# A change to a kernel

A Trainium2 kernel in raw Bass. Each change is traced through the code before it is run; then its result is given, and at the end why.

## The inputs

From the reference program:

~~~python
D_MODEL = 1024
BATCH = 1
SEQ = 256
DEPTH = 2
N_MIXERS = 2
N_A = (DEPTH + 1) // 2
N_B = DEPTH // 2
EPS = 1e-6
A_HEADS = 4
A_DQK = D_MODEL // 8
A_DV = D_MODEL // 4
A_CHUNK = 64
A_TOK = 2 * A_HEADS * A_DQK + 2 * A_HEADS * A_DV + 2 * A_HEADS
B_HEADS = 16
B_KV_HEADS = 2
B_GROUP = B_HEADS // B_KV_HEADS
B_HD = D_MODEL // 16
B_WINDOW = 128
B_BLOCK = 128
B_TOK = (B_HEADS + 2 * B_KV_HEADS) * B_HD
ROT_DIM = B_HD // 4
ROPE_THETA = 500000.0
N_MEM = 256
M_HEADS = 4
M_HD = D_MODEL // 8
M_Q = M_HEADS * M_HD
A_IN = A_TOK + M_Q
B_IN = B_TOK + M_Q
A_OUT = A_HEADS * A_DV + M_Q
B_OUT = B_HEADS * B_HD + M_Q
D_FF = 256 * ((8 * D_MODEL // 3 + 255) // 256)
DEPTH_2 = 1
CHUNK = 64
SSD_EXPAND = 2
SSD_INNER = SSD_EXPAND * D_MODEL
SSD_HEAD_DIM = 64
SSD_HEADS = SSD_INNER // SSD_HEAD_DIM
SSD_GROUPS = 4
SSD_HPG = SSD_HEADS // SSD_GROUPS
SSD_STATE = 128
SSD_CONV = 4
SSD_XBC = SSD_INNER + 2 * SSD_GROUPS * SSD_STATE
SCONV_DIM = D_MODEL
SCONV_K = 3
def setup_inputs(seed=0):
    out = dict(first_inputs(seed))
    for name, value in second_inputs(seed + 1).items():
        if name != "x":
            out[name + "_2"] = value
    return out
def setup_inputs(seed=0):
    import zlib
    import numpy as np
    out = dict(_drawn_inputs(seed))
    spreads = {}
    factors = {'mem_norm_g': 8.0,
     'ffn2_norm_g': 2.892,
     'xa_q_norm_g': 8.0,
     'xa_k_norm_g': 8.0,
     'a_h_norm_g': 3.782,
     'b_q_norm_g': 8.0,
     'b_k_norm_g': 8.0,
     'b_sinks': 200.0,
     'ssd_conv_b_2': 30.692,
     'norm_mix_w_2': 3.495,
     'd_skip_2': 57.0,
     'ssd_norm_w_2': 41.845,
     'norm_ffn_w_2': 5.353}
    for name, (base, spread) in spreads.items():
        noise = np.random.default_rng([zlib.crc32(name.encode()), seed]).standard_normal(out[name].shape)
        drawn = base * np.exp(spread * noise) if base else spread * noise
        out[name] = __import__('jax').numpy.asarray(drawn.astype(out[name].dtype))
    for name, factor in factors.items():
        out[name] = (out[name] * factor).astype(out[name].dtype)
    return out
~~~

## The kernel

This version passes the check below. Parts that the changes do not touch are left out, as marked.

~~~python
from contextlib import ExitStack
import concourse.bass as bass
import numpy as np
from concourse import mybir
F32 = mybir.dt.float32
F32R = mybir.dt.float32r
I32 = mybir.dt.int32
U16 = mybir.dt.uint16
ALU = mybir.AluOpType
ACT = mybir.ActivationFunctionType
AXX = mybir.AxisListType.X
P = 128
T = 256
D = 1024
# ... lines 15 to 17 left out
RING = 3
UNIT = 2048
EPS = 1e-6
NEG = -1e30
A_HD, M_HD, B_HD = 128, 128, 64
# ... lines 23 to 26 left out
SETS = {"lnexp": "natural_log_exp_and_others", "silu": "silu_and_others", "exp": "exp_and_others"}
# ... lines 28 to 35 left out
    def at(self, step):
        return self.known[step] if self.known else 1
def plan_units():
    first, opens = {}, []
    def add(name, pattern):
# ... lines 41 to 47 stand in the diff
    add("ffn1", ffn)
    add("ffn2", ffn)
    add("mixb", "g" * 7)
    add("mixb_out", "d" * (A_OUT // 256))
    add("ffn3", ffn)
    add("dt", "g")
    add("bc", "gggg")
# ... lines 55 to 65 left out
def build(nc, a, out, known=None):
    U, OPENS = plan_units()
# ... lines 68 to 70 left out
    vec, act_, pe_, pool_, root_ = (counts[e] for e in ("vec", "act", "pe", "pool", "root"))
    with ExitStack() as ctx:
        def sb(name, shape, dt=F32):
            return ctx.enter_context(nc.sbuf_tensor(name, shape, dt))
        def sem(name):
            return ctx.enter_context(nc.semaphore(name))
        w_raw = sb("w_raw", [P, RING, UNIT])
        w_hi = sb("w_hi", [P, RING, UNIT], F32R)
        w_lo = sb("w_lo", [P, RING, UNIT], F32R)
        x = sb("x", [P, 2, D])
        xg_hi = sb("xg_hi", [P, DT, T], F32R)
        xg_lo = sb("xg_lo", [P, DT, T], F32R)
        y_hi = sb("y_hi", [P, 16, T], F32R)
        y_lo = sb("y_lo", [P, 16, T], F32R)
# ... lines 85 to 90 stand in the diff
        cols = sb("cols", [P, 3, P])
        mask = sb("mask", [P, 384])
        band = sb("band", [P, 1536])
        window = band[:, 0:384]
        block_ones, rotate, swap = (band[:, 896 + k * P:1024 + k * P] for k in range(3))
        pair_rows = sb("pair_rows", [P, 2])
        head_rows = sb("head_rows", [P, 4, 4])
# ... lines 98 to 103 left out
        small = sb("small", [P, 64])
        mem_k = sb("mem_k", [P, 4, T])
        mem_v = sb("mem_v", [P, 2, 512])
        scr = sb("scr", [P, 14336])
        ps = ctx.enter_context(nc.psum_tensor("ps", [P, 8, 512], F32))
        STAT = 7
        def KB(at, size):
            return scr[:, int(at * 256):int((at + size) * 256)]
        def tiles(ap, n=T):
            return ap.rearrange("p (k t) -> p k t", t=n)
        rows, early = tiles(KB(12, 1.5), P), KB(13.5, 0.5)[0:24]
        pos = KB(39, 1).bitcast(I32)
        sq_out = tiles(KB(0, 8), D)
        gate_s, h_s = tiles(KB(8, 2)), tiles(KB(10, 2))
        h_words = KB(16, 2).bitcast(U16).rearrange("p (w b c) -> p w b c", w=2, b=4)
        h_sent = KB(16, 2).bitcast(U16)
# ... lines 120 to 125 stand in the diff
        w_split = sem("w_split")
        w_used = sem("w_used")
# ... lines 128 to 131 left out
        piece_landed = {(u, j): sem(f"piece_landed{u}{j}") for u, n in ((0, 4), (1, 2)) for j in range(n)}
# ... lines 133 to 137 left out
        turned = sem("turned")
        fin_loaded = sem("fin_loaded")
        x_new = sem("x_new")
        xh_ready, xl_ready = sem("xh_ready"), sem("xl_ready")
        squared, stat_done = sem("squared"), sem("stat_done")
        rs_vec, rs_act = sem("rs_vec"), sem("rs_act")
# ... lines 144 to 152 stand in the diff
        def row_src(w, r, c):
            v = w[bass.ds(r, 512), :].rearrange("(k p) c -> p k c", p=P)[:, :, bass.ds(c, 512)]
            return v[:, 0:2], v[:, 2:4]
        def d_src(w, r):
            v = w[bass.ds(r, 256), :].rearrange("(k p) c -> p k c", p=P)
            return v[:, 0:1], v[:, 1:2]
        FFNS = [(a["ffn1_w_in"][0], a["ffn1_w_in"][0], FF, a["ffn1_w_out"][0]), (a["ffn2_w_in"][0], a["ffn2_w_in"][0], FF, a["ffn2_w_out"][0]),
                (a["ffn1_w_in"][1], a["ffn1_w_in"][1], FF, a["ffn1_w_out"][1]), (a["ffn2_w_in"][1], a["ffn2_w_in"][1], FF, a["ffn2_w_out"][1]),
                (a["w_gate_2"][0], a["w_up_2"][0], 0, a["w_down_2"][0])]
        def gu_src(f, half, i):
            gate, up, at, _ = FFNS[f]
# ... lines 164 to 195 left out
        def col(name, k=0):
            tile, at = GAIN[name]
            return cols[:, tile, at + k:at + k + 1]
        PHASES = [("mem", "mem", None), ("ffn0", "ffn0", None), ("mixa", "mix0", 0.5), ("ffn1", "ffn1", 1.0),
# ... lines 200 to 206 stand in the diff
        FINAL = ((0, 0, 512), (0, 512, 512), (1, 0, 512), (1, 512, 256), (1, 768, 256))
        fin_sum, fin_b, fin_v, fin_y, fin_t = (small[:, 8 * k:8 * k + 8] for k in range(5))
        def quarters(n):
            return QUARTERS if n < len(PHASES) - 1 else ((0, 0), (0, 1), (1, 0), (1, 1))
        def quarter(tt, half):
            return ps[:, 2 * half + tt, :]
        def turn_bank(n, k):
            name = PHASES[n][0]
            if n < 2:
                return k // 2
            if name.startswith("ffn"):
# ... lines 218 to 223 stand in the diff
        nth = {int(p[0][3:]): k for k, p in enumerate(q for q in PHASES if q[0].startswith("ffn"))}
        a_q, a_k = tiles(KB(0, 4)), tiles(KB(4, 4))
        a_nm, a_v = tiles(KB(8, 4)), tiles(KB(16, 8), D)
# ... lines 227 to 314 left out
        def bank(u):
            return 4 + u % RING
        def wide(ap, n=2):
            return ap.unsqueeze(1).broadcast_to([ap.shape[0], n, ap.shape[1]])
        A_rows = nc.dram_tensor("ssd_decay_rows", (32, T), F32).ap()
        a_spread = nc.dram_tensor("mixer_rows", (2, 4, T), F32).ap()
        block = ctx.enter_context(nc.Block())
        def mem_quarter(eng, q):
# ... lines 323 to 331 stand in the diff
                if isinstance(i, int) and u + 6 * i >= NU:
                    return
                if u >= RING:
                    sp.wait_ge(w_split, u - RING + 1 + 6 * i)
                raw = w_raw[:, u % RING, :]
                width = UNIT // len(src)
                for j, part in enumerate(src):
                    if split_cols:
                        dst = raw.rearrange("p (k c) -> p k c", k=4)[:, :, 256 * j:256 * j + 256]
                    else:
                        dst = raw[:, width * j:width * j + width].rearrange("p (k c) -> p k c", k=part.shape[1])
                    sp.dma_start(dst, part).then_inc(piece_landed[u, j] if u < 2 else w_landed[u % RING], 16)
            def ffn(f):
# ... lines 345 to 348 left out
                def turn_back(i):
                    sp.wait_ge(ffn_cut, 2 * ((NI - 1) * nth[f] + i) + 2)
                    sp.dma_start_transpose(out=h_back, in_=h_sent).then_inc(ffn_back, 16)
# ... lines 352 to 354 left out
                for i in range(1, NI):
# ... lines 356 to 358 left out
                    if f == 4 and i == 2:
                        sp.dma_start(fin_gain, a["final_norm_w_2"].partition_broadcast(P)).then_inc(fin_loaded, 16)
                load(u + 3 * NI - 1, down_src(f, NI - 1))
            def small_inputs():
                sp.wait_ge(pool_done, pool_.at("rows 0"))
                for at, ap, n, tile in vec_rows[2:]:
                    w = ap.shape[1]
                    for c in range(0, P, w):
                        sp.dma_start(rows[at:at + n, tile, c:c + w], ap).then_inc(loaded, 16)
                for j in range(2):
                    sp.dma_start(gate_bias[:, j:j + 1], a["a_gate_b"][0][4 * j:4 * j + 4].unsqueeze(1)).then_inc(loaded, 16)
                for dst, src in ((dt_bias, a["dt_bias_2"]), (a_log, a["a_log_2"])):
                    sp.dma_start(dst, src[0].unsqueeze(1)).then_inc(loaded, 16)
                for dst, src in ((sinks[:, :], a["b_sinks"]), (d_all, a["d_skip_2"]), (pos, a["positions"])):
                    sp.dma_start(dst, src[0].partition_broadcast(P)).then_inc(loaded, 16)
                sp.dma_start(inv_freq[:, :], a["inv_freq"]).then_inc(loaded, 16)
# ... lines 375 to 388 stand in the diff
                    sp.wait_ge(vec_done, vec.at(step))
                    sp.dma_start(a_spread[k], a_rows[0:4, row]).then_inc(a_stored, 16)
                    sp.wait_ge(a_stored, 16 * k + 16)
                    sp.dma_start(dst, a_spread[k].partition_broadcast(P)).then_inc(landed, 16)
                for j, c in enumerate((A_GATES, 0, 256, 512, 768)):
                    load(u + j, g_src(w, c))
# ... lines 395 to 408 left out
            def ssd():
                w = a["w_in_2"][0]
                load(U["dt"], g_src(w, SSD_DT))
                def decay_rows(j):
                    if j == 0:
                        sp.wait_ge(rows_stored, 16)
# ... lines 415 to 458 left out
        def _(pool):
# ... lines 460 to 498 left out
            def ssd():
# ... lines 500 to 512 left out
            def ffn(f):
# ... lines 514 to 534 left out
        def _(act):
            roots = [0]
            def round_(u, i=0):
                if isinstance(i, int) and u + 6 * i >= NU:
                    return
                act.wait_ge(w_landed[u % RING], 32 * (u // RING + (u % RING == 2)) + 64 * i)
                if u >= RING:
                    act.wait_ge(w_used, u - RING + 1 + 6 * i)
                act.activation(w_hi[:, u % RING, :], w_raw[:, u % RING, :], ACT.Copy).then_inc(w_rounded, 1)
            def round_piece(u, j, n):
                act.wait_ge(piece_landed[u, j], 16)
                c = slice(UNIT // n * j, UNIT // n * (j + 1))
                done = act.activation(w_hi[:, u, c], w_raw[:, u, c], ACT.Copy)
                if j == n - 1:
                    done.then_inc(w_rounded, 1)
                else:
                    done.then_inc(act_done, act_(f"M round {u} {j}"))
            def evacuated(u, i=0):
                act.wait_ge(drained[u % RING], fills[u] + 2 * i)
# ... lines 554 to 566 left out
            def round_halves(u):
                act.wait_ge(w_landed[u % RING], 32 * (u // RING + (u % RING == 2)))
                act.wait_ge(w_used, u - RING + 1)
                act.activation(w_hi[:, u % RING, 0:1024], w_raw[:, u % RING, 0:1024], ACT.Copy).then_inc(act_done, act_("S round half"))
                act.activation(w_hi[:, u % RING, 1024:], w_raw[:, u % RING, 1024:], ACT.Copy).then_inc(w_rounded, 1)
# ... lines 572 to 581 left out
            def root(y, v, load=True):
                k = roots[0]
                roots[0] += 1
                if load:
                    act.preload_act_table_set(SETS["lnexp"])
                act.wait_ge(rs_vec, 4 * k + 1)
                act.activation(y, v, ACT.Ln).then_inc(rs_act, 1)
                act.wait_ge(rs_act, 2 * k + 1)
                act.activation(y, y, ACT.Exp, scale=-0.5).then_inc(rs_act, 1)
            def ffn(f, n, gain):
                u = U[f"ffn{f}"]
                if f:
                    norm(n, gain, u)
# ... lines 595 to 604 stand in the diff
                def silu(g, i, tt, it=0):
                    if tt == 0:
                        act.wait_ge(ffn_gu, NI * nth[f] + i + 1)
                    else:
                        act.wait_ge(w_used, g + 2 + 6 * it)
                    act.activation(gate_s[:, tt], ps[:, 4 + tt, 0:256], ACT.Silu, scale=rcol[:, tt:tt + 1]).then_inc(ffn_silu, 1)
                def hidden_high(i, p):
                    act.wait_ge(ffn_joined, (NI - 1) * nth[f] + i + 1)
                    act.activation(y_hi[:, 2 * p:2 * p + 2], h_t, ACT.Copy).then_inc(ffn_hh, 1)
                def step(g, i, p, it=0, last=False):
# ... lines 615 to 617 left out
                    for tt in range(2):
                        silu(g, i, tt, it)
                    round_(g + 4, it)
                    if last:
                        act.wait_ge(ffn_ht, nth[f] + 1)
                        act.activation(y_hi[:, 2 * p:2 * p + 2], tiles(ps[:, 6, :]), ACT.Copy).then_inc(ffn_hh, 1)
                silu(u, 0, 0)
# ... lines 625 to 633 stand in the diff
                    for j in range(2):
                        act.activation(rope[:, j], rope[:, j], ACT.Sin).then_inc(act_done, act_(f"rope {j}"))
                for i in range(3, NI):
                    step(u + 3 * i - 1, i, i % 2, last=i == NI - 1)
# ... lines 638 to 659 stand in the diff
                round_(u + 5)
            def query_squares(tag, u, xq, xsq, layer):
                for j in range(2):
                    evacuated(u + j)
                    q = xq[:, 2 * j:2 * j + 2]
                    act.activation(xsq[:, 2 * j:2 * j + 2], q, ACT.Square).then_inc(act_done, act_(f"{tag} xsq {j}"))
                    act.activation(q, q, ACT.Identity, scale=gain_qk[:, layer:layer + 1]).then_inc(act_done, act_(f"{tag} xq {j}"))
# ... lines 667 to 673 left out
            def mem_turned(tag, pt, base):
                for h in range(4):
                    act.wait_ge(pe_done, pe_.at(f"{tag} m pT {h}"))
                    act.activation(pt[:, 2 * h:2 * h + 2], tiles(ps[:, base + h, :]),
                                   ACT.Copy).then_inc(act_done, act_(f"{tag} m pT {h}"))
            def mem_high(tag, base):
                act.wait_ge(pe_done, pe_.at(f"{tag} m o"))
                act.activation(y_hi[:, 8:12], tiles(ps[:, base:base + 2, :].rearrange("p a b -> p (a b)")),
                               ACT.Copy).then_inc(act_done, act_(f"{tag} m hi"))
            def mixa(n, gain):
# ... lines 684 to 704 left out
                def value_columns(g):
                    for tt in range(2):
                        act.wait_ge(w_used, u + 7 + 2 * g)
                        act.activation(a_v[:, tt, 512 * g:512 * g + 512], ps[:, value_bank(g, tt), :], ACT.Identity,
                                       scale=rcol[:, tt:tt + 1]).then_inc(act_done, act_(f"A v {g} {tt}"))
# ... lines 710 to 727 left out
                def tanh(j):
                    evacuated(u + 11 + j)
                    act.activation(a_o[:, 2 * j:2 * j + 2], a_o[:, 2 * j:2 * j + 2], ACT.Tanh,
                                   scale=0.5).then_inc(act_done, act_(f"A tanh {j}"))
# ... lines 732 to 824 left out
            def ssd(n, gain):
# ... lines 826 to 905 left out
                for j in range(4):
# ... lines 907 to 913 left out
                    for t in range(2):
                        act.activation(tiles(sc_v[:, q])[:, t], tiles(sc_prod[:, q])[:, t], ACT.Identity,
                                       scale=col("sconv_w2", 2 * j + t)).then_inc(act_done, act_(f"S stap {j} {t}"))
                conv_high(3)
                def merged_high(g):
                    for i in range(2):
                        act.wait_ge(pe_done, pe_.at(f"S mT {g}"))
                        act.activation(xg_hi[:, 4 * g + 2 * i:4 * g + 2 * i + 2], tiles(ps[:, B_BANK[g][i], :]), ACT.Copy).then_inc(act_done, act_(f"S mhi {2 * g + i}"))
# ... lines 922 to 928 left out
            def branch_gate(name, g):
                for tt in range(2):
                    act.wait_ge(w_used, U[name] + 2 * g + 2)
                    act.wait_ge(pool_done, pool_.at("S zsq 3" if name == "ga" else "S zsq 7"))
                    act.wait_ge(vec_done, vec.at("S r half"))
                    act.activation(s_gate[name, tt][:, 512 * g:512 * g + 512], ps[:, gate_bank(g, tt), :], ACT.Tanh,
                                   scale=r_half[:, tt:tt + 1]).then_inc(act_done, act_(f"S {name} {g} {tt}"))
            def z_square(i):
                act.wait_ge(vec_done, vec.at(f"S yz {i}"))
                act.activation(s_z[i], s_x[:, 2 * i:2 * i + 2], ACT.Square).then_inc(act_done, act_(f"S zsq {i}"))
            def high_tiles(ks):
# ... lines 940 to 948 stand in the diff
                if name.startswith("ffn"):
                    ffn(int(name[3:]), n, gain)
                elif name != "final":
                    {"mem": mem, "mixa": mixa, "mixb": mixb, "ssd": ssd}[name](n, gain)
            n = norm_of["final"][0]
            act.preload_act_table_set(SETS["lnexp"])
            def sum_square(k):
                tt, c, w = FINAL[k]
                act.wait_ge(x_new, 4 * (n - 2) + k + 1)
                act.activation(sq_out[:, tt, c:c + w], x[:, tt, c:c + w], ACT.Square, accum_out=fin_sum[:, k:k + 1]).then_inc(act_done, act_(f"F sq {k}"))
            def seed(tt, k):
                act.wait_ge(vec_done, vec.at(f"F b {tt}"))
                act.wait_ge(act_done, act_.at(f"F sq {k}"))
                act.activation(fin_y[:, tt:tt + 1], fin_sum[:, k:k + 1], ACT.Ln, scale=1.0 / D, bias=fin_b[:, tt:tt + 1]).then_inc(act_done, act_(f"F ln {tt}"))
                act.wait_ge(act_done, act_.at(f"F ln {tt}"))
                act.activation(fin_y[:, tt:tt + 1], fin_y[:, tt:tt + 1], ACT.Exp, scale=-0.5).then_inc(act_done, act_(f"F y {tt}"))
            def output(tt):
                act.wait_ge(vec_done, vec.at(f"F r {tt}"))
                act.wait_ge(vec_done, vec.at(f"x gain {tt}"))
                act.activation(yout[:, tt, 0:512], x_gain[:, tt, 0:512], ACT.Identity, scale=rcol[:, tt:tt + 1]).then_inc(act_done, act_(f"out {tt} 0"))
# ... lines 969 to 979 left out
        def _(dve):
# ... lines 981 to 995 left out
            def split_piece(u, j, n):
                if j == n - 1:
                    dve.wait_ge(w_rounded, u + 1)
                else:
                    dve.wait_ge(act_done, act_.at(f"M round {u} {j}"))
                c = slice(UNIT // n * j, UNIT // n * (j + 1))
                done = dve.tensor_tensor(w_lo[:, u, c], w_raw[:, u, c], w_hi[:, u, c].bitcast(F32), ALU.subtract)
                if j == n - 1:
                    done.then_inc(w_split, 1)
                else:
                    done.then_inc(vec_done, vec(f"M split {u} {j}"))
# ... lines 1007 to 1013 left out
            def add(n, factor, u, j):
                tt, h = quarters(n)[j]
                xc = x[:, tt, 512 * h:512 * h + 512]
                if j < 3:
                    dve.wait_ge(acc_ready, 3 * (n - 2) + j + 1)
                else:
                    dve.wait_ge(w_used, u)
                dve.scalar_tensor_tensor(out=xc, in0=quarter(tt, h), scalar=factor, in1=xc,
                                         op0=ALU.mult, op1=ALU.add).then_inc(x_new, 1)
# ... lines 1023 to 1033 left out
            def root(*args, **kw):
                for _ in root_steps(*args, **kw):
                    pass
            def root_steps(result, stat, v, y, t, scale, eps=EPS, name=None):
                k = roots[0]
                roots[0] += 1
                if name:
                    root_.found[name] = 4 * k + 1
                dve.tensor_scalar(v, stat, scale, eps, ALU.mult, ALU.add).then_inc(rs_vec, 1)
                yield
                dve.wait_ge(rs_act, 2 * k + 2)
                dve.tensor_tensor(t, y, y, ALU.mult).then_inc(rs_vec, 1)
                yield
                dve.wait_ge(rs_vec, 4 * k + 2)
                dve.scalar_tensor_tensor(out=t, in0=t, scalar=-0.5, in1=v, op0=ALU.mult,
                                         op1=ALU.mult).then_inc(rs_vec, 1)
                yield
                dve.wait_ge(rs_vec, 4 * k + 3)
                dve.scalar_tensor_tensor(out=result, in0=t, scalar=1.5, in1=y, op0=ALU.add,
                                         op1=ALU.mult).then_inc(rs_vec, 1)
                dve.wait_ge(rs_vec, 4 * k + 4)
            def token_root(n):
                dve.wait_ge(squared, 2 * n + 2)
                root(rcol, ssq[:, 0:2], rn_v, rn_y, rn_t, 1.0 / D, name=f"norm {n}")
            def token_row(n):
                token_root(n)
                row_copy(n)
            def row_copy(n):
                dve.wait_ge(stat_done, MIXES.index(PHASES[n][0]) + 1)
                dve.tensor_copy(rstd[:, :], ps[:, STAT, 0:T]).then_inc(vec_done, vec(f"rstd {n}"))
                dve.wait_ge(vec_done, vec.at(f"rstd {n}"))
            def evac(dst, u, i=0, scale=1.0, r=None, at=None):
                dve.wait_ge(w_used, u + 1 + 6 * i)
                dve.scalar_tensor_tensor(out=dst, in0=tiles(ps[:, bank(u) if at is None else at, :]), scalar=scale, in1=wide(rstd[:, :] if r is None else r),
                                         op0=ALU.mult, op1=ALU.mult).then_inc(drained[u % RING], 1)
            def ffn(f, n, gain, factor):
# ... lines 1070 to 1074 left out
                token_root(n)
# ... lines 1076 to 1078 left out
                        dve.scalar_tensor_tensor(out=h_s[:, tt], in0=ps[:, 4 + tt, 256:512], scalar=rcol[:, tt:tt + 1], in1=gate_s[:, tt],
                                                 op0=ALU.mult, op1=ALU.mult).then_inc(ffn_h, 1)
                def hidden_low(i, p, h=None):
# ... lines 1082 to 1088 stand in the diff
                    if more:
                        next(extra, None)
                    split(g + 3, it)
                    product(i)
                    if more:
                        next(extra, None)
# ... lines 1095 to 1097 left out
                    if more:
                        next(extra, None)
                product(0)
# ... lines 1101 to 1107 stand in the diff
                    dve.wait_ge(vec_done, vec.at("cols"))
                    gains()
                step(u + 5, 2, 0, more=True)
                for _ in extra:
                    pass
                bodies = (NI - 3) // 2
                with dve.Fori(0, bodies - 1) as b:
                    step(u + 8, 2 * b + 3, 1, b)
                    step(u + 11, 2 * b + 4, 0, b)
                step(u + 8 + 6 * (bodies - 1), NI - 2, 1)
# ... lines 1118 to 1150 stand in the diff
                                             in1=col(f"xa_k{l}"), op0=ALU.mult, op1=ALU.mult).then_inc(vec_done, vec(f"gain_qk {l}"))
                dve.tensor_scalar(gain_b[:, 0:1], col("b_q"), B_HD ** -0.5, None, ALU.mult).then_inc(vec_done, vec("gain_b"))
# ... lines 1153 to 1156 left out
            def rope_angles():
# ... lines 1158 to 1306 left out
            def mixb(n, gain, factor):
# ... lines 1308 to 1346 left out
                        dve.tensor_tensor(b_s[:, h % 8], ps[:, BANK["S", h], 0:384], window[:, :], ALU.add).then_inc(vec_done, vec(f"B s {h}"))
# ... lines 1348 to 1372 left out
                def shifts(b):
                    m, neg, _, sk, _ = (b_stat[:, k, 4 * b:4 * b + 4] for k in range(5))
# ... lines 1375 to 1383 left out
                def probs(b):
                    _, _, den, sk, inv = (b_stat[:, k, 4 * b:4 * b + 4] for k in range(5))
# ... lines 1386 to 1455 left out
            def ssd(n, gain, factor):
# ... lines 1457 to 1495 left out
                def times_dt(j):
# ... lines 1497 to 1499 left out
                    for tt in range(2):
                        dst = s_xdt[:, tt, 256 * (j % 2):256 * (j % 2) + 256].rearrange("p (h e) -> p h e", e=64)
# ... lines 1502 to 1735 left out
        def _(pe):
            def block_passes(dst, wsl, w_at, xh, xl, start, stop, inc=None):
                s = wsl
                hi, lo = w_hi[:, s, w_at:w_at + P], w_lo[:, s, w_at:w_at + P]
                pe.matmul(dst, hi, xh, start=start, stop=False, skip_group_check=True)
                pe.matmul(dst, hi, xl, start=False, stop=False, skip_group_check=True)
                last = pe.matmul(dst, lo, xh, start=False, stop=stop, skip_group_check=True)
                return last
            def row_passes(dst, xh, xl, s, at, start, stop, width=512):
                hi, lo = w_hi[:, s, at:at + width], w_lo[:, s, at:at + width]
                pe.matmul(dst, xh, hi, start=start, stop=False, skip_group_check=True)
                pe.matmul(dst, xh, lo, start=False, stop=False, skip_group_check=True)
                return pe.matmul(dst, xl, hi, start=False, stop=stop, skip_group_check=True)
            def g_unit(u, i=0, X=None, kt0=0, offs=(0, P), into=None, norm=None, opens=True, ready=None):
# ... lines 1750 to 1757 left out
                for n, off, k in order:
# ... lines 1759 to 1761 left out
                    if norm is not None and n == 0:
# ... lines 1763 to 1765 left out
                        pe.wait_ge(xl_ready, 8 * norm + k + 1)
# ... lines 1767 to 1770 left out
                last.then_inc(w_used, 1)
            def norm_pair(u, norm):
                for v in (u, u + 1):
                    pe.wait_ge(drained[v % RING], fills[v] - 1)
                for h in range(2):
                    for v, offs in ((u, (0,)), (u + 1, (0, P))):
                        if (v, h) == (u + 1, 0):
                            pe.wait_ge(vec_done, vec.at("S split half"))
                        else:
                            pe.wait_ge(w_split, v + 1)
                        for n, off in enumerate(offs):
                            for k in range(4 * h, 4 * h + 4):
                                pe.wait_ge(xl_ready, 8 * norm + k + 1)
                                last = block_passes(ps[:, bank(v), n * T:n * T + T], v % RING, k * 256 + off, xg_hi[:, k], xg_lo[:, k],
                                                    n == 0 and k == 0, k == 7)
                        if h:
                            last.then_inc(w_used, 1)
# ... lines 1788 to 1808 stand in the diff
                    for tt in range(2):
                        last = pe.transpose(block_of(0, k)[:, tt * P:tt * P + P], memin[:, tt, k * P:k * P + P], ident[:, :])
                last.then_inc(pe_done, pe_(f"M turn {q}"))
            def gate_up(u, half_, it=0, norm=None, first=None):
                s = u % RING
                pe.wait_ge(w_split, u + 1 + 6 * it)
                for tt in range(2):
                    if first is not None:
                        pe.wait_ge(ffn_h, first + tt)
                    for k in range(4):
                        kt = 4 * half_ + k
                        if norm is not None and tt == 0:
                            pe.wait_ge(xl_ready, 8 * norm + kt + 1)
                        tok = slice(tt * P, tt * P + P)
# ... lines 1823 to 1828 left out
                last.then_inc(w_used, 1)
            def row_unit(u, banks, X, kt0, start, stop):
                s = u % RING
                pe.wait_ge(w_split, u + 1)
                for tt in range(2):
                    tok = slice(tt * P, tt * P + P)
                    for k in range(4):
                        last = row_passes(ps[:, banks[tt], :], X[0][:, kt0 + k, tok], X[1][:, kt0 + k, tok], s, 512 * k, start and k == 0, stop and k == 3)
                last.then_inc(w_used, 1)
            def d_unit(u, it=0, Y=None, y0=0, start=False, norm=None, hidden=None):
# ... lines 1839 to 1841 left out
                for j, (tt, h) in enumerate(quarters(norm or 0)):
                    tok = slice(tt * P, tt * P + P)
# ... lines 1844 to 1861 left out
                last.then_inc(w_used, 1)
            def turn(n, j):
# ... lines 1864 to 1870 left out
            def token_row(n):
                pe.wait_ge(rs_vec, root_.at(f"norm {n}") + 3)
                for tt in range(2):
                    last = pe.matmul(ps[:, STAT, tt * P:tt * P + P], rcol[:, tt:tt + 1].broadcast_to([P, P]), ident[:, :], start=True, stop=True)
                last.then_inc(stat_done, 1)
# ... lines 1876 to 1886 stand in the diff
                    last.then_inc(pe_done, pe_("vectors"))
                gate_up(u + 1, 1, norm=n)
                def hidden(i):
                    pe.wait_ge(ffn_h, 2 * (NI * nth[f] + i) + 2)
                    for fb in range(2):
                        for tt in range(2):
                            last = pe.transpose(ps[:, 6, fb * T + tt * P:fb * T + tt * P + P], h_s[:, tt, fb * P:fb * P + P], ident[:, :])
# ... lines 1894 to 1898 left out
                    return 2 * (NI * nth[f] + i) + 1
                for i in (1, 2):
# ... lines 1901 to 1908 stand in the diff
                    for j in range(2):
                        gate_up(u + 8 + 3 * j, 0, b, first=taken(2 * b + 2 + j))
# ... lines 1911 to 1915 left out
                    gate_up(v + 9 + 3 * j, 1)
                    down(v + 10 + 3 * j, NI - 3 + j, j, hidden=(lambda: hidden(NI - 1)) if j else None)
# ... lines 1918 to 1945 stand in the diff
                for h in range(4):
                    pe.wait_ge(act_done, act_.at(f"{tag} xsq {h // 2}"))
                    for tt in range(2):
                        last = pe.matmul(ps[:, STAT, 2 * h + tt:2 * h + tt + 1], xsq[:, h, tt * P:tt * P + P], ones[:, 0:1], start=True, stop=True)
# ... lines 1950 to 1971 left out
            def mixa(n):
                u, v = U["mixa"], U["mixa_out"]
                def value_unit(j):
                    if j == 0:
                        for k in (2, 3):
                            evacuated(u + k)
                    if j == 2:
                        pe.wait_ge(vec_done, vec.at("A s 1"))
                    row_unit(u + 5 + j, [value_bank(j // 2, tt) for tt in range(2)], (xg_hi, xg_lo), 4 * (j % 2), j % 2 == 0, j % 2 == 1)
# ... lines 1981 to 2040 left out
            def mixb(n):
# ... lines 2042 to 2066 left out
                def scores(b):
# ... lines 2068 to 2070 left out
                    for h in range(4 * b, 4 * b + 4):
# ... lines 2072 to 2075 left out
                        half_ = slice(64 * e, 64 * e + 64)
# ... lines 2077 to 2172 left out
            def ssd(n):
                norm_pair(U["dt"], n)
                def columns():
                    pe.wait_ge(vec_done, vec.at("S cross"))
                    for k, r in enumerate((s_dt[:, 0:P], s_dt[:, P:], s_nA[:, 0:P], s_nA[:, P:], s_cross[:, 0:P], s_A[:, 0:P], s_A[:, P:])):
                        last = pe.transpose(ps[:, STAT, 32 * k:32 * k + 32], r, ident[0:32, 0:32])
                    last.then_inc(pe_done, pe_("S cols"))
# ... lines 2180 to 2293 left out
def kernel(**inputs):
# ... lines 2295 to 2303 left out
    _, marks = program(None)
    nc, _ = program(marks)
    return run_bass_kernel_spmd(nc, [arrays], core_ids=[0]).results[0]["out_0_dram"]
~~~

## The check

Each version is built for the chip and then run in the instruction-level simulator with its race detector on. The run must end, and the outputs must be finite and agree with the reference within bounds. A version can fail by a data race, a semaphore race, a deadlock, NaN or inf, wrong values, a read of memory that it has not written, or a refusal by the build. The simulator fills memory that was never written with NaN and refuses most reads of bytes that still belong to an earlier tile.

## Change 1, to the kernel above

~~~diff
--- before.py
+++ after.py
@@ -41,7 +41,7 @@
         first[name] = len(opens)
         opens.extend(c == "g" for c in pattern)
     ffn = "d" * (3 * NI)
-    add("mem", "gggg")
+    add("mem", "dddd")
     add("ffn0", ffn)
     add("mixa", "ggggg" + "dddd" + "g" * 6)
     add("mixa_out", "d" * (A_OUT // 256))
@@ -85,6 +85,7 @@
         rstd = sb("rstd", [P, T])
         r2 = sb("r2", [P, T])
         norms = sb("norms", [P, 12])
+        mem_r = sb("mem_r", [P, 2])
         ssq, rn_v, rn_y, rn_t, rcol = norms[:, 0:4], norms[:, 4:6], norms[:, 6:8], norms[:, 8:10], norms[:, 10:12]
         ident = sb("ident", [P, P])
         ones = sb("ones", [P, P])
@@ -120,6 +121,10 @@
         h_back = KB(18, 2).bitcast(U16).rearrange("p (b t) -> p b t", t=P)
         h_t = tiles(KB(20, 2))
         memin = tiles(KB(24, 8), D)
+        key_rows, key_squares = KB(32, 4), KB(40, 4)
+        key_sum, key_r, key_v, key_t = (small[:, 8 * k:8 * k + 8] for k in range(1, 5))
+        def by_head(ap):
+            return ap.rearrange("p (c d) -> p c d", d=M_HD)
         fin_gain, x_gain, yout = KB(12, 4), tiles(KB(16, 8), D), tiles(KB(24, 8), D)
         w_landed = [sem(f"w_landed{s}") for s in range(RING)]
         w_rounded = sem("w_rounded")
@@ -144,9 +149,6 @@
         ffn_gu, ffn_silu, ffn_h, ffn_ht, ffn_hh, ffn_hl = (sem(n) for n in ("ffn_gu", "ffn_silu", "ffn_h", "ffn_ht", "ffn_hh", "ffn_hl"))
         ffn_cut, ffn_back, ffn_joined = (sem(n) for n in ("ffn_cut", "ffn_back", "ffn_joined"))
         vec_done, act_done, pe_done, pool_done = (sem(n) for n in ("vec_done", "act_done", "pe_done", "pool_done"))
-        def g_pieces(w, c):
-            v = w.rearrange("(k p) c -> p k c", p=P)[:, :, bass.ds(c, 256)]
-            return tuple(v[:, 2 * q:2 * q + 2] for q in range(4))
         def g_src(w, c):
             v = w.rearrange("(k p) c -> p k c", p=P)[:, :, bass.ds(c, 256)]
             return v[:, 0:4], v[:, 4:8]
@@ -200,7 +202,7 @@
                   ("ffn2", "ffn2", 0.5), ("mixb", "mix1", 0.5), ("ffn3", "ffn3", 1.0), ("ssd", "ssd", 0.5),
                   ("ffn4", "ffn4", 0.5),
                   ("final", "final", 1.0)]
-        MIXES = [p[0] for p in PHASES if not p[0].startswith("ffn")]
+        MIXES = [p[0] for p in PHASES if p[0].startswith("mix") or p[0] == "ssd"]
         LAST = ([p[0] for p in PHASES if p[0].startswith("ffn")] or [""])[-1]
         norm_of = {p[0]: (n, p[1], p[2]) for n, p in enumerate(PHASES)}
         QUARTERS = ((0, 0), (1, 0), (0, 1), (1, 1))
@@ -218,6 +220,8 @@
                 return 6 + k // 2 % 2
             return (4 + (U[{"ssd": "dt"}.get(name, name)] + 2) % RING, STAT)[k // 2 % 2]
         def block_of(n, k):
+            if n == 0:
+                return ps[:, k % 4, (k // 4) * T:(k // 4) * T + T]
             return ps[:, turn_bank(n, k), (k % 2) * T:(k % 2) * T + T]
         def normed_of(n):
             return (xg_hi, xg_lo) if n else (y_hi, y_lo)
@@ -323,9 +327,8 @@
             c = slice(256 * q, 256 * q + 256)
             eng.dma_start(memin[:, :, c], a["mem"][0].rearrange("(k p) d -> p k d", p=P)[:, :, c]).then_inc(mem_loaded[q], 16)
         def key_piece(eng, j):
-            part = g_pieces(a["mem_w_kv"], 0)[j]
-            dst = w_raw[:, U["mem"] % RING, 512 * j:512 * j + 512].rearrange("p (k c) -> p k c", k=2)
-            eng.dma_start(dst, part).then_inc(piece_landed[0, j], 16)
+            dst = w_raw[:, U["mem"] % RING, 512 * j:512 * j + 512]
+            eng.dma_start(dst, a["mem_w_kv"][P * j:P * j + P, 0:512]).then_inc(piece_landed[0, j], 16)
         @block.sync
         def _(sp):
             def load(u, src, i=0, split_cols=False):
@@ -375,14 +378,14 @@
             def mem():
                 for at, ap, m, _ in vec_rows[0:2]:
                     sp.dma_start(early[at:at + m], ap).then_inc(gain_loaded, 16)
-                key_piece(sp, 0)
-                mem_quarter(sp, 1)
+                key_piece(sp, 1)
                 key_piece(sp, 2)
+                mem_quarter(sp, 2)
                 mem_quarter(sp, 3)
-                for j in (1, 2):
-                    load(U["mem"] + j, g_src(a["mem_w_kv"], 256 * j))
+                load(U["mem"] + 1, row_src(a["mem_w_kv"], 512, 0))
+                load(U["mem"] + 2, row_src(a["mem_w_kv"], 0, 512))
                 sp.dma_start(x[:, :, :], a["x"][0].rearrange("(k p) d -> p k d", p=P)).then_inc(x_loaded, 16)
-                load(U["mem"] + 3, g_src(a["mem_w_kv"], 768))
+                load(U["mem"] + 3, row_src(a["mem_w_kv"], 512, 512))
             def mixa():
                 w, u = a["a_w_in"][0], U["mixa"]
                 def spread(k, row, step, dst, landed):
@@ -595,10 +598,13 @@
                 else:
                     for tt in range(2):
                         square(n, tt)
+                    for tt in range(2):
+                        act.wait_ge(w_used, u)
+                        act.activation(mem_v[:, tt], ps[:, 6 + tt, :], ACT.Identity, scale=mem_r[:, tt:tt + 1]).then_inc(act_done, act_(f"M v {tt}"))
                     round_(u + 2)
                     for j in range(2):
-                        act.wait_ge(pe_done, pe_.at("M v"))
-                        act.activation(mem_v[:, j], ps[:, 2 + j, :], ACT.Copy).then_inc(act_done, act_(f"M v {j}"))
+                        act.wait_ge(pe_done, pe_.at("M kT"))
+                        act.activation(mem_k[:, 2 * j:2 * j + 2], tiles(ps[:, j, :]), ACT.Copy).then_inc(act_done, act_(f"M kT {j}"))
                 root(rn_y, rn_v)
                 act.preload_act_table_set(SETS["silu"])
                 act.wait_ge(rs_vec, root_.at(f"norm {n}") + 3)
@@ -625,9 +631,6 @@
                 round_(u + 3)
                 silu(u, 0, 1)
                 step(u + 2, 1, 1)
-                if f == 0:
-                    root(KB(48, 4), KB(44, 4))
-                    act.preload_act_table_set(SETS["silu"])
                 step(u + 5, 2, 0)
                 if f == 1:
                     act.wait_ge(vec_done, vec.at("sine 0"))
@@ -638,22 +641,31 @@
             def mem(n, gain):
                 u = U["mem"]
                 act.wait_ge(vec_done, vec.at("mem gain"))
-                for q in range(4):
-                    for k in (2 * q, 2 * q + 1):
-                        act.wait_ge(pe_done, pe_.at(f"M turn {q}"))
-                        act.activation(y_hi[:, k], block_of(n, k), ACT.Identity, scale=col(gain, k)).then_inc(xh_ready, 1)
-                    round_piece(u, q, 4)
+                def columns(k):
+                    act.wait_ge(pe_done, pe_.at(f"M turn {k // 2}"))
+                    if k > 3:
+                        act.wait_ge(xl_ready, k - 3)
+                    act.activation(y_hi[:, k], block_of(n, k), ACT.Identity, scale=col(gain, k)).then_inc(xh_ready, 1)
+                for k in range(4):
+                    columns(k)
+                    round_piece(u, k, 4)
                 for j in range(2):
+                    columns(4 + 2 * j)
+                    columns(5 + 2 * j)
                     round_piece(u + 1, j, 2)
+                round_(u + 2)
                 for tt in range(2):
                     square(n, tt)
                 root(rn_y, rn_v, load=False)
-                round_(u + 2)
-                for j in range(2):
-                    evacuated(u + j)
-                    act.activation(tiles(KB(40 + 2 * j, 2)), mem_k[:, 2 * j:2 * j + 2],
-                                   ACT.Square).then_inc(act_done, act_(f"M sq {j}"))
+                for tt in range(2):
+                    act.wait_ge(rs_vec, root_.at(f"norm {n}") + 3)
+                    act.wait_ge(w_used, u + 2)
+                    act.activation(key_rows[:, 512 * tt:512 * tt + 512], ps[:, 4 + tt, :], ACT.Identity,
+                                   scale=mem_r[:, tt:tt + 1]).then_inc(act_done, act_(f"M k {tt}"))
+                act.wait_ge(act_done, act_.at("M k 1"))
+                act.activation(key_squares, key_rows, ACT.Square).then_inc(act_done, act_("M sq"))
                 round_(u + 3)
+                root(key_r, key_v, load=False)
                 round_(u + 4)
                 for half_ in range(2):
                     high(n + 1, PHASES[1][1], half_)
@@ -940,9 +952,9 @@
                 for k in ks:
                     act.wait_ge(vec_done, vec.at(f"S yn {k}"))
                     act.activation(y_hi[:, k], s_x[:, k], ACT.Copy).then_inc(act_done, act_(f"S hi {k}"))
-            for q in (0, 2):
+            for q in (0, 1):
                 mem_quarter(act, q)
-                key_piece(act, q + 1)
+                key_piece(act, 3 * q)
             act.preload_act_table_set(SETS["lnexp"])
             for name, gain, _ in PHASES:
                 n = norm_of[name][0]
@@ -1082,7 +1094,7 @@
                     dve.wait_ge(ffn_hh, NI * nth[f] + i + 1)
                     dve.tensor_tensor(y_lo[:, 2 * p:2 * p + 2], h_t if h is None else h, y_hi[:, 2 * p:2 * p + 2].bitcast(F32),
                                       ALU.subtract).then_inc(ffn_hl, 1)
-                extra = iter(()) if f > 1 else rope_angles() if f else mem_keys()
+                extra = rope_angles() if f == 1 else iter(())
                 def step(g, i, p, it=0, more=False, last=False):
                     split(g + 2, it)
                     hidden_low(i - 1, 1 - p)
@@ -1101,7 +1113,6 @@
                 split(u + 3)
                 step(u + 2, 1, 1, more=f == 1)
                 if f == 0:
-                    next(extra)
                     dve.wait_ge(pe_done, pe_.at("vectors"))
                     dve.tensor_copy(cols[:, 0, N_EARLY:], ps[:, STAT, N_EARLY:P]).then_inc(vec_done, vec("cols 0"))
                     dve.tensor_copy(cols[:, 1:, :], ps[:, STAT, P:3 * P].rearrange("p (a b) -> p a b", a=2)).then_inc(vec_done, vec("cols"))
@@ -1118,33 +1129,34 @@
                 step(u + 11 + 6 * (bodies - 1), NI - 1, 0, last=True)
             def mem(n, gain, factor):
                 u = U["mem"]
-                for q in range(4):
-                    for k in (2 * q, 2 * q + 1):
-                        dve.wait_ge(xh_ready, 2 * q + 2)
-                        dve.scalar_tensor_tensor(out=y_lo[:, k], in0=block_of(n, k), scalar=col(gain, k), in1=y_hi[:, k].bitcast(F32),
-                                                 op0=ALU.mult, op1=ALU.subtract).then_inc(xl_ready, 1)
-                    split_piece(u, q, 4)
+                def columns(k):
+                    dve.wait_ge(xh_ready, k + 1)
+                    dve.scalar_tensor_tensor(out=y_lo[:, k], in0=block_of(n, k), scalar=col(gain, k), in1=y_hi[:, k].bitcast(F32),
+                                             op0=ALU.mult, op1=ALU.subtract).then_inc(xl_ready, 1)
+                for k in range(4):
+                    columns(k)
+                    split_piece(u, k, 4)
                 for j in range(2):
+                    columns(4 + 2 * j)
+                    columns(5 + 2 * j)
                     split_piece(u + 1, j, 2)
-                token_root(n)
                 split(u + 2)
-                row_copy(n)
-                evac(mem_k[:, 0:2], u)
-                evac(mem_k[:, 2:4], u + 1)
+                dve.wait_ge(squared, 2)
+                root(mem_r[:, :], ssq[:, 0:2], rn_v, rn_y, rn_t, 1.0 / D, name=f"norm {n}")
+                dve.wait_ge(act_done, act_.at("M sq"))
+                dve.tensor_reduce(key_sum, by_head(key_squares), AXX, ALU.add).then_inc(vec_done, vec("M ksum"))
+                dve.wait_ge(vec_done, vec.at("M ksum"))
+                steps = root_steps(key_r, key_sum, key_v, key_r, key_t, 1.0 / M_HD)
+                next(steps)
                 split(u + 3)
-                evac(tiles(KB(32, 2)), u + 2)
+                for _ in steps:
+                    pass
+                dve.tensor_tensor(by_head(key_rows), by_head(key_rows), key_r.unsqueeze(2).broadcast_to([P, 8, M_HD]),
+                                  ALU.mult).then_inc(vec_done, vec("M k"))
                 split(u + 4)
                 for half_ in range(2):
                     low(n + 1, PHASES[1][1], half_)
-                evac(tiles(KB(34, 2)), u + 3)
-                dve.wait_ge(pe_done, pe_.at("M ksum"))
-                dve.tensor_copy(KB(44, 4), ps[:, 0:2, :].rearrange("p a b -> p (a b)")).then_inc(vec_done, vec("M ksum"))
                 split(u + 5)
-            def mem_keys():
-                r = KB(48, 4)
-                dve.wait_ge(vec_done, vec.at("M ksum"))
-                yield from root_steps(r, KB(44, 4), KB(44, 4), r, KB(52, 4), 1.0 / M_HD)
-                dve.tensor_tensor(mem_k[:, :], mem_k[:, :], tiles(r), ALU.mult).then_inc(vec_done, vec("mem_k"))
             def gains():
                 for l in range(2):
                     dve.scalar_tensor_tensor(out=gain_qk[:, l:l + 1], in0=col(f"xa_q{l}"), scalar=M_HD ** -0.5,
@@ -1788,21 +1800,23 @@
                         elif v == u:
                             turn(norm, 2)
                             turn(norm, 3)
-            def mem_unit(u, n, start=None):
-                for j in range(n):
-                    if start:
-                        start(j)
-                    if j == n - 1:
+            def key_tile(k):
+                u, j = U["mem"] + k // 4, k % 4
+                pe.wait_ge(xl_ready, k + 1)
+                if k < 4:
+                    if k == 3:
                         pe.wait_ge(w_split, u + 1)
                     else:
-                        pe.wait_ge(vec_done, vec.at(f"M split {u} {j}"))
-                    for half_, off in enumerate((0, P)):
-                        for k in range(8 // n * j, 8 // n * (j + 1)):
-                            if start:
-                                pe.wait_ge(xl_ready, k + 1)
-                            last = block_passes(ps[:, bank(u), half_ * T:half_ * T + T], u, k * 256 + off, y_hi[:, k], y_lo[:, k],
-                                                half_ == 0 and k == 0, k == 7)
-                last.then_inc(w_used, 1)
+                        pe.wait_ge(vec_done, vec.at(f"M split {u} {k}"))
+                elif k < 6:
+                    pe.wait_ge(vec_done, vec.at(f"M split {u} 0"))
+                else:
+                    pe.wait_ge(w_split, u + 1)
+                for tt in range(2):
+                    tok = slice(tt * P, tt * P + P)
+                    last = row_passes(ps[:, 4 + tt, :], y_hi[:, k, tok], y_lo[:, k, tok], u % RING, 512 * j, k == 0, k == 7)
+                if j == 3:
+                    last.then_inc(w_used, 1)
             def mem_turn_in(q):
                 pe.wait_ge(mem_loaded[q], 16)
                 for k in (2 * q, 2 * q + 1):
@@ -1876,11 +1890,11 @@
             def ffn(f, n):
                 u = U[f"ffn{f}"]
                 if f == 0:
-                    for v in range(u - 3, u):
-                        evacuated(v)
+                    pe.wait_ge(act_done, act_.at("M k 1"))
                 gate_up(u, 0, norm=n)
                 if f == 0:
-                    mem_values(u - 2)
+                    key_turn()
+                    pe.wait_ge(act_done, act_.at("M v 1"))
                     pe.wait_ge(loaded, 16 * N_SMALL)
                     for tile in range(3):
                         last = pe.transpose(ps[:, STAT, tile * P:tile * P + P], rows[:, tile, :], ident[:, :])
@@ -1901,8 +1915,7 @@
                     gate_up(u + 3 * i - 1, 0, first=taken(i - 1))
                     gate_up(u + 3 * i, 1)
                     if f == 0 and i == 1:
-                        pe.wait_ge(act_done, act_.at("M v 1"))
-                        pe.wait_ge(vec_done, vec.at("M ksum"))
+                        pe.wait_ge(act_done, act_.at("M kT 1"))
                     down(u + 3 * i + 1, i - 1, (i - 1) % 2, start=i == 1)
                 bodies = (NI - 3) // 2
                 with pe.Fori(0, bodies - 1) as b:
@@ -1918,28 +1931,30 @@
                 down(u + 3 * NI - 1, NI - 1, 0, norm=n + 1)
             def mem(n):
                 u = U["mem"]
+                def value_unit(j):
+                    row_unit(u + 2 + j, (6, 7), (y_hi, y_lo), 4 * j, j == 0, j == 1)
+                key_tile(0)
                 mem_turn_in(1)
+                key_tile(1)
+                key_tile(2)
                 mem_turn_in(2)
-                mem_unit(u, 4, start=lambda q: q == 1 and mem_turn_in(3))
-                mem_unit(u + 1, 2)
-                token_row(n)
-                g_unit(u + 2, X=(y_hi, y_lo))
+                key_tile(3)
+                key_tile(4)
+                mem_turn_in(3)
+                for k in (5, 6, 7):
+                    key_tile(k)
+                value_unit(0)
                 pe.wait_ge(x_loaded, 16)
                 for j in range(4):
                     turn(n + 1, j)
-                g_unit(u + 3, X=(y_hi, y_lo))
-                pe.wait_ge(xl_ready, 8 * n + 16)
-                for h in range(4):
-                    pe.wait_ge(act_done, act_.at(f"M sq {h // 2}"))
-                    last = pe.matmul(ps[:, h // 2, (h % 2) * T:(h % 2) * T + T], ones[:, :], tiles(KB(40, 4))[:, h],
-                                     start=True, stop=True)
-                last.then_inc(pe_done, pe_("M ksum"))
-            def mem_values(u):
-                for mt in range(2):
-                    for k in range(4):
-                        evacuated(u + k // 2)
-                        last = pe.transpose(ps[:, 2 + mt, k * P:k * P + P], tiles(KB(32, 4))[:, k, mt * P:mt * P + P], ident[:, :])
-                last.then_inc(pe_done, pe_("M v"))
+                value_unit(1)
+            def key_turn():
+                pe.wait_ge(vec_done, vec.at("M k"))
+                for tt in range(2):
+                    for h in range(4):
+                        last = pe.transpose(ps[:, h // 2, (h % 2) * T + tt * P:(h % 2) * T + tt * P + P],
+                                            key_rows[:, 512 * tt + h * P:512 * tt + h * P + P], ident[:, :])
+                last.then_inc(pe_done, pe_("M kT"))
             def evacuated(u):
                 pe.wait_ge(drained[u % RING], fills[u])
             def query_sums(tag, xsq):
~~~

### Trace

1. The diff, in order.
   - `plan_units`: "mem" goes from `gggg` to `dddd`, so `drained`/`fills` no longer count its four units.
   - New `mem_r` [P,2]; `key_rows` KB(32,4), `key_squares` KB(40,4); `key_sum`, `key_r`, `key_v`, `key_t` in `small[:, 8:40]`.
   - `g_pieces` removed; `MIXES` loses "mem" and "final"; `block_of(0,k)` becomes bank k%4, half k//4.
   - `key_piece` and the loads become row tiles; the quarters are spread differently over the queues.
   - ACT: `columns`, `M k`, `M sq`, `M v`, `M kT`, and a second root in `mem`; the root in ffn0 goes.
   - DVE: `columns`, `mem_r` root, key sum, key scaling; `mem_keys` removed.
   - PE: `key_tile`, `value_unit`, `key_turn`; `mem_unit`, `mem_values` and `token_row(0)` removed.

2. Are all input pieces loaded once? ACT issues quarters 0 and 1 and key pieces 0 and 3 (`3 * q`). SP issues pieces 1 and 2 and quarters 2 and 3. Unit 0 piece j is rows 128j..128j+127, columns 0:512, at raw words 512j. Unit 1 is `row_src(w, 512, 0)`: two parts of [P,2,512], 1024 words each, raising `piece_landed[1, j]`. Units 2 and 3 are rows 0 and 512 of columns 512:1024. `w_landed` is waited at 32 for units 2, 3 and 4 (`u // RING + (u % RING == 2)` is 1 each time), and each load adds 2 × 16. Consistent.

3. Shapes in `key_tile`: lhsT `y_hi[:, k, tok]` is [128,128], rhs `w_hi[:, u % RING, 512*j : +512]`, output one whole bank 4+tt. Tiles 0..3 are unit 0 and 4..7 are unit 1, j = k%4. `start` only at k=0, `stop` at 7. The interleaved transposes go to banks 0..3, so no `first_mm` clears banks 4 or 5. Values accumulate over units 2 and 3 in banks 6 and 7, with `turn(1, j)` between them in banks 0..3 (`turn_bank` returns k//2). The sums survive.

4. Does a new turn hit a bank still being read? Blocks k and k+4 now share a bank, and the Trainium skill's PSUM page says any two engines in one bank and quadrant collide, even at different columns.
   - `mem_turn_in(1)` writes banks 2, 3 while blocks 0, 1 are read in banks 0, 1.
   - `mem_turn_in(2)` writes banks 0, 1 after `key_tile(2)` has waited `xl_ready` 3; blocks 0 and 1 are then read by ACT (`xh_ready` precedes) and by DVE.
   - `mem_turn_in(3)` writes banks 2, 3 after `key_tile(4)` waited 5; blocks 2 and 3 are done.
   - ACT reading block 4 in bank 0 against DVE on block 0: `act.wait_ge(xl_ready, k - 3)` gives 1 at k=4 and 4 at k=7. DVE reads block k only after `xh_ready` k+1.
   - `turn(1, ...)` follows `key_tile(7)`, which waits `xl_ready` 8.
   The call of `mem_turn_in(0)` is in left-out lines; the old `mem` also began with quarter 1.

5. Can that chain deadlock? ACT: columns 0, piece 0, columns 1, piece 1, then columns 2 needs `M turn 1`. PE reaches it after `key_tile(0)`, which needs `xl_ready` 1 and `M split 0 0`, both from work already issued. Columns 4 needs `M turn 2`, behind `key_tile(2)`: `xl_ready` 3 and split piece 2, rounded before columns 3. Columns 6 needs `M turn 3`, behind `key_tile(4)`, which needs `M split 1 0`; ACT does `round_piece(1, 0)` before columns 6. Afterwards `key_tile(6)` needs `w_split` 2. No cycle.

6. `w_used` values: tile 3, tile 7, and two value units give 1, 2, 3, 4. `M k` waits u+2 = 2, so banks 4 and 5 are complete. `M v` waits `w_used` ≥ 4 with u = U["ffn0"] = 4. `round_(3)` waits 1, `round_(4)` 2, `round_(5)` 3, `round_(6)` 4. Each is reached without needing that instruction.

7. Root numbering must match across engines. ACT: mem k=0, keys k=1, ffn0 k=2. DVE: `root(mem_r, ...)` k=0, `root_steps(key_r, ...)` k=1, `token_root(1)` k=2. The mem_keys pair left both sides. For k=1 DVE does `next(steps)`, then `split(u + 3)` which needs `w_rounded` 4; ACT does `round_(u + 3)` before its root, so no cycle. `M k` waits `root_.at("norm 0") + 3` = 4, when `mem_r` has been written; `M v` is later on ACT. ACT's rewrite of `ssq` for n=1 comes after it waited `rs_vec` 1, and more, so DVE's read is ordered.

8. The key path on DVE: it waits `M sq`, and ACT waits `M k 1` before squaring. The reduce input is [P,8,128], output [P,8]; the index is 4·tt+h, as `key_rows` has 512·tt+128·h. The `M ksum` wait orders the sum before its read. The generator, run to its end, waits `rs_vec` 8, so `key_r` is complete before the in-place multiply. ACT has finished reading `key_rows` by `M sq`. Does small columns 8..39 hold something else at this time? Printed users (`fin_*`) are at the end; other slices are not printed. Scratch: memin KB 24..32, rows 36..32 do not overlap it: `key_rows` is 32..36, `pos` 39..40, squares 40..44.

9. Correction to step 8: the range meant is simply 32..36 for `key_rows`; no overlap with memin, `pos`, `sq_out` or `h_t`.

10. `key_turn` writes banks 0 and 1 after `gate_up(u, 0, norm=1)`, which waits `xl_ready` up to 12. Blocks 0..3 of n=1 lie in banks 0 and 1 and are then read by both engines; blocks 4..7 are in banks 2 and 3. It waits `M k` for the scaled rows. The layout, bank h//2 and (h%2)·T + tt·P, matches `mem_k[:, 2*j:2*j+2]` from bank j. `down` with `start=i == 1` overwrites banks 0..3: `M kT 1` is waited and `gate_up(u + 1, 1, norm=n)` waited 16. Closed.

11. Banks 4..7 in ffn0: PE waits `M k 1` before gate/up writes banks 4 and 5, and `M v 1` before the vectors go to STAT = 7. Bank 6 is next written by `hidden`, after that wait in PE order. At the start, early gains leave STAT before `xl_ready` can rise, since ACT waits "mem gain". ACT order M v, round 6, M kT, root 2: M kT needs only gate_up unit 4 on PE and `M k` from the mem phase on DVE. No cycle through `token_root(1)`.

12. Numerics: `mem_r` is a per-token scale, and tokens are on partitions, so ACT's `scale` is right for keys and values. Key normalisation uses 1/128 per head and EPS, as before. `mem_v[:, tt]` has tokens on partitions and 512 columns, as the old transposes gave. `xa_k` gain remains in `gain_qk`.

13. `MIXES.index` shifts to 0 for mixa; PE's `token_row(0)` and its `stat_done` increment go too. The `drained` counts fall with `fills` from the same plan. Any remaining waits for removed names such as "mem_k" would be in left-out lines.

14. Space: printed tensors come to 73728 + 8192 + 16384 + 32768 + 2048 + 48 + 1024 + 1536 + 1536 + 6144 + 72 + 256 + 8192 + 57344 = 209272 bytes against about 212992. The left-out tensors are not countable; the addition is 8 bytes plus any padding.

15. Weighing: no printed line fails. The riskiest new access is PE turning blocks 4..7 into banks that ACT and DVE read, closed by `pe.wait_ge(xl_ready, k + 1)` in `key_tile(2)` and `key_tile(4)`. Residual doubt lies in unseen users of `small` and of removed marks. The forecast is a pass.

Verdict before the run: it passes the check (chance of passing: 86 in 100).

### Result

The version passed the check.

## Why change 1 passed

A near version failed with a data race:

~~~text
PsumBankConflict: PSUM bank conflict (core 0): PE WRITE(ps) and the earlier Activation READ(ps) both use PSUM bank 2, partitions 0-31, and nothing orders them: the earlier instruction is Activation instruction #36 and engine PE is only synchronized with Activation instructions through #34.
Prior Instruction I-1623 : ACT Activation wait:S[turned]>=2 out=[dt.float32r@xg_hi_set+1280:[[2048, 128], [1, 256]]] in=[dt.float32@ps_set+1280:[[4096, 128], [1, 256]], 0, dt.float32@cols_set+13:[[384, 128], [1, 1]], 0] func=ActivationFunctionType.Identity  update:S[xh_ready]++1
[cut]
~~~

From that version to this one:

~~~diff
--- before.py
+++ after.py
@@ -605,5 +605,5 @@
                     for j in range(2):
                         act.wait_ge(pe_done, pe_.at("M kT"))
-                        act.activation(mem_k[:, 2 * j:2 * j + 2], tiles(ps[:, 2 + j, :]), ACT.Copy).then_inc(act_done, act_(f"M kT {j}"))
+                        act.activation(mem_k[:, 2 * j:2 * j + 2], tiles(ps[:, j, :]), ACT.Copy).then_inc(act_done, act_(f"M kT {j}"))
                 root(rn_y, rn_v)
                 act.preload_act_table_set(SETS["silu"])
@@ -1953,5 +1953,5 @@
                 for tt in range(2):
                     for h in range(4):
-                        last = pe.transpose(ps[:, 2 + h // 2, (h % 2) * T + tt * P:(h % 2) * T + tt * P + P],
+                        last = pe.transpose(ps[:, h // 2, (h % 2) * T + tt * P:(h % 2) * T + tt * P + P],
                                             key_rows[:, 512 * tt + h * P:512 * tt + h * P + P], ident[:, :])
                 last.then_inc(pe_done, pe_("M kT"))
~~~

The tightest place is `key_turn()`. It runs on PE right after `gate_up(u, 0, norm=n)`, while ACT and DVE are still evacuating the eight turned blocks of x. For n=1 those blocks sit two to a bank in banks 0 to 3, as `turn_bank` returns `k // 2`.

That gate_up has `half_` 0, so `pe.wait_ge(xl_ready, 8 * norm + kt + 1)` reaches only 9 to 12. This releases blocks 0 to 3, which fill banks 0 and 1. `vec.at("M k")` adds nothing, because DVE issues it before `low(n + 1, ...)`. Writing `ps[:, h // 2, ...]` therefore stays in banks already read.

The near version wrote `2 + h // 2`. Its message names ACT reading `ps_set+1280`, the second half of bank 2, into `xg_hi_set+1280`: block 5, whose `xl_ready` is 14. PE was synchronized with ACT only through #34 and the read is #36, which fits a limit at block 3 (numbering likely).

The rule is the PSUM page's: two engines may not be in one bank and quadrant at once. The message reports that nothing orders the two accesses to bank 2.

The later overwrite by `down` is held by `act_.at("M kT 1")` and by `gate_up(u + 1, 1, norm=n)`, which waits up to 16. No chip run is shown.

The trace in hindsight. The forecast was right. Step 10 decided it: it found `xl_ready` up to 12, blocks 0 to 3 in banks 0 and 1, and blocks 4 to 7 in banks 2 and 3, which is exactly what separates the two versions. Step 15 ranked the `mem` turns as riskiest, while the near version failed in `key_turn`.

False words: step 8 "rows 36..32" should be 32..36, put right in step 9. Step 1 "the root in ffn0 goes": only `root(KB(48, 4), KB(44, 4))` goes, and `root(rn_y, rn_v)` stays, as step 7 counts.

The doubts about other users of `small`, waits on removed names, the call of `mem_turn_in(0)` and the space total rested on left-out lines. The pass settles them for the simulator.

To carry over. When a change makes PE write scratch into PSUM banks that other engines are still evacuating, count which blocks the semaphore waits before the write have released, and map those blocks to banks.
